# A change to a kernel

A Trainium2 kernel in Tile. Each change is traced through the code before it is run; then its result is given, and at the end why.

## The inputs

From the reference program:

~~~python
D_MODEL = 1024
BATCH = 1
SEQ = 2048
DEPTH = 1
MLSTM_HEADS = 4
MLSTM_HEAD_DIM = 128
MLSTM_WIDTH = MLSTM_HEADS * MLSTM_HEAD_DIM
MLSTM_CHUNK = 128
N_GATES = 4 * MLSTM_HEADS
MLA_HEADS = 4
QK_NOPE = 128
QK_ROPE = 64
V_HEAD = 128
Q_LORA = 256
KV_LORA = 128
MLA_WIDTH = MLA_HEADS * V_HEAD
Q_BLOCK = 128
ROPE_THETA = 10000.0
D_MIX = MLSTM_WIDTH + MLA_WIDTH
OFF_Q = 0
OFF_K = OFF_Q + MLSTM_WIDTH
OFF_V = OFF_K + MLSTM_WIDTH
OFF_O = OFF_V + MLSTM_WIDTH
OFF_G = OFF_O + MLSTM_WIDTH
OFF_CQ = OFF_G + N_GATES
OFF_CKV = OFF_CQ + Q_LORA
OFF_KR = OFF_CKV + KV_LORA
IN_COLS = OFF_KR + QK_ROPE
D_FF = 2816
CONV_WIDTH = 3
PLE_DIM = 256
EPS = 1e-6
kernel_name = 'hybrid_mlstm_mla_convffn_block'
_drawn_inputs = setup_inputs
def setup_inputs(seed: int = 0) -> dict:
    key = jax.random.key(seed)
    ks = jax.random.split(key, 24)
    f32 = jnp.float32
    def nrm(k, shape, scale):
        return jax.random.normal(k, shape, f32) * scale
    def gain(k, shape):
        return 1.0 + 0.02 * jax.random.normal(k, shape, f32)
    gate_i = nrm(ks[4], (DEPTH, 2, MLSTM_HEADS), 0.1)
    gate_f = jnp.linspace(3.0, 6.0, MLSTM_HEADS, dtype=f32) + nrm(ks[5], (DEPTH, 2, MLSTM_HEADS), 0.1)
    b_gates = jnp.stack([gate_i, gate_f], axis=2).reshape(DEPTH, N_GATES)
    return {
        'x': nrm(ks[0], (BATCH, SEQ, D_MODEL), 1.0),
        'p': nrm(ks[1], (DEPTH, BATCH, SEQ, PLE_DIM), 1.0),
        'ln_mix_g': gain(ks[2], (DEPTH, D_MODEL)),
        'w_in': nrm(ks[3], (DEPTH, D_MODEL, IN_COLS), D_MODEL ** -0.5),
        'b_gates': b_gates,
        'conv_qk_w': nrm(ks[6], (DEPTH, CONV_WIDTH, 2 * MLSTM_WIDTH), CONV_WIDTH ** -0.5),
        'conv_qk_b': nrm(ks[7], (DEPTH, 2 * MLSTM_WIDTH), 0.02),
        'mlstm_norm_g': gain(ks[8], (DEPTH, MLSTM_WIDTH)),
        'q_norm_g': gain(ks[9], (DEPTH, Q_LORA)),
        'w_uq': nrm(ks[10], (DEPTH, Q_LORA, MLA_HEADS * (QK_NOPE + QK_ROPE)), Q_LORA ** -0.5),
        'kv_norm_g': gain(ks[11], (DEPTH, KV_LORA)),
        'w_ukv': nrm(ks[12], (DEPTH, KV_LORA, MLA_HEADS * (QK_NOPE + V_HEAD)), KV_LORA ** -0.5),
        'w_out': nrm(ks[13], (DEPTH, D_MIX, D_MODEL), D_MIX ** -0.5),
        'ln_ffn_g': gain(ks[14], (DEPTH, D_MODEL)),
        'w_up': nrm(ks[15], (DEPTH, D_MODEL, 2 * D_FF), D_MODEL ** -0.5),
        'conv_ffn_w': nrm(ks[16], (DEPTH, CONV_WIDTH, 2 * D_FF), CONV_WIDTH ** -0.5),
        'conv_ffn_b': nrm(ks[17], (DEPTH, 2 * D_FF), 0.02),
        'w_down': nrm(ks[18], (DEPTH, D_FF, D_MODEL), D_FF ** -0.5),
        'ple_norm_g': gain(ks[19], (DEPTH, D_MODEL)),
        'w_ple_gate': nrm(ks[20], (DEPTH, D_MODEL, D_MODEL), D_MODEL ** -0.5),
        'w_ple_proj': nrm(ks[21], (DEPTH, PLE_DIM, D_MODEL), PLE_DIM ** -0.5),
        'ple_post_g': gain(ks[22], (DEPTH, D_MODEL)),
        'final_g': gain(ks[23], (D_MODEL,)),
    }
def setup_inputs(seed=0):
    import zlib
    import numpy as np
    out = dict(_drawn_inputs(seed))
    spreads = {}
    factors = {'ln_mix_g': 4.211,
     'conv_qk_b': 64.0,
     'mlstm_norm_g': 31.963,
     'q_norm_g': 8.0,
     'kv_norm_g': 8.0,
     'ln_ffn_g': 4.344,
     'conv_ffn_b': 4.432,
     'ple_norm_g': 64.0,
     'ple_post_g': 56.512,
     'final_g': 8.462}
    for name, (base, spread) in spreads.items():
        noise = np.random.default_rng([zlib.crc32(name.encode()), seed]).standard_normal(out[name].shape)
        drawn = base * np.exp(spread * noise) if base else spread * noise
        out[name] = __import__('jax').numpy.asarray(drawn.astype(out[name].dtype))
    for name, factor in factors.items():
        out[name] = (out[name] * factor).astype(out[name].dtype)
    return out
~~~

## The kernel

This version passes the check below. Parts that the changes do not touch are left out, as marked.

~~~python
from contextlib import ExitStack
import itertools
from itertools import chain
import concourse.bass as bass
import concourse.tile as tile
from concourse import mybir
from concourse.masks import make_identity
from concourse._compat import with_exitstack
F32 = mybir.dt.float32
F32R = mybir.dt.float32r
BF16 = mybir.dt.bfloat16
AF = mybir.ActivationFunctionType
# ... lines 13 to 16 left out
P = 128
S = 2048
D = 1024
KT = D // P
NT = S // P
NH = 4
W_IN_COLS = 2512
OFF_K = 512
OFF_V = 1024
OFF_O = 1536
OFF_R = 2048
NREST = W_IN_COLS - OFF_R
DFF = 2816
NC2 = DFF // P
# ... lines 31 to 37 stand in the diff
def pause(n):
    for _ in range(n):
        yield
def _f(ap):
    return ap.bitcast(F32)
def _rot(kind, idx):
    idx = list(idx)
# ... lines 45 to 48 left out
class Block:
    def __init__(self, ctx, tc, d):
# ... lines 51 to 54 left out
        self.cst = ctx.enter_context(tc.tile_pool(name="cst", bufs=1))
        self.sm1 = ctx.enter_context(tc.tile_pool(name="sm1", bufs=1))
# ... lines 57 to 59 left out
        self.ident = self.cst.tile([P, P], F32, name="ident")
        make_identity(nc, self.ident)
        self.nhalf = self.cst.tile([P, 8], F32, name="nhalf")
        nc.vector.memset(self.nhalf, -0.5)
        self.gt = self.cst.tile([P, 16, 16], F32, name="gt")
        self.raw, self.ops, self.p1tag = {}, {}, None
# ... lines 66 to 73 left out
        self.wo_d = dt([NH, P, D], F32, name="wo_d")
# ... lines 75 to 77 left out
        self.r_d = dt([S], F32, name="r_d")
# ... lines 79 to 88 left out
    def at(self, tag, shape, dt=F32, name=None):
        pool = {"x": self.px, "w": self.pw}.get(tag[0], self.place)
        return pool.tile(shape, dt, name=name or f"pl_{tag}", tag=tag)
    def stat(self, n, name):
        t = self.smp.tile([P, 1 if n == 1 else 8], F32, name=name, tag="c1" if n == 1 else "c8")
        return t[:, 0:n]
    def split(self, src, hi, lo, act=True, sub=None):
        nc = self.nc
        if act:
            nc.scalar.copy(hi, src)
        else:
            nc.vector.tensor_copy(hi, src)
        (sub or nc.vector).tensor_tensor(lo, src, _f(hi), op=ALU.subtract)
    def split_g(self, src, g, hi, lo):
        nc = self.nc
        nc.scalar.activation(hi, src, AF.Copy, scale=g)
        nc.vector.scalar_tensor_tensor(lo, src, g, _f(hi), op0=ALU.mult, op1=ALU.subtract)
    def mm3(self, out, lh, ll, rh, rl, first, last, more=False):
# ... lines 107 to 109 left out
        mm(out, lh, rh, start=False, stop=last)
    def rsq(self, ssq, n, inv, r=None):
        nc = self.nc
        t = self.stat(n, "rsm")
        nc.gpsimd.tensor_scalar(t, ssq, inv, EPS, op0=ALU.mult, op1=ALU.add)
        r = self.stat(n, "rsr") if r is None else r
        nc.gpsimd.tensor_tensor(r, t, self.nhalf[:, :n], op=ALU.pow)
        return r
    def row_bcast(self, tile_, ap, n):
        self.nc.sync.dma_start(tile_, ap.unsqueeze(0).broadcast_to([P, n]))
        return tile_
    def run(self, out):
# ... lines 122 to 126 left out
        pools(left, "left", ("sc", 4))
        pools(right, "right", ("tr", 2), ("pv", 1), ("ml", 1))
# ... lines 129 to 136 left out
        left.close()
    def bank(self, shape=None, name="bk"):
        return self.psc.tile(shape or [P, 512], F32, name=name, tag="sc")
    def tbank(self, shape=None, name="tb"):
        return self.ptr.tile(shape or [P, 4, P], F32, name=name, tag="tr")
    def in_proj(self):
# ... lines 143 to 148 stand in the diff
            x = xs.pop(st)
            for kt in range(KT):
                self.mm3(ps[:, :NREST], x[:, 0, kt], x[:, 1, kt], ws[kt][:, 0, :NREST], ws[kt][:, 1, :NREST],
                         kt == 0, kt == KT - 1)
            return ps
# ... lines 154 to 178 stand in the diff
                if kt % 2 == 0:
                    raws.append(self.at(f"w{8 + kt // 2}", [P, 2, 512], name="wraw"))
                xr.append(self.at(f"t{kt}", [P, 512], name="x_c"))
                if kt < 2:
                    nc.sync.dma_start(raws[0][:, kt, :NREST], w_in[0, :, kt, OFF_R:OFF_R + NREST])
                    if kt == 0:
                        nc.scalar.dma_start(gcol, d["g_turned"])
# ... lines 186 to 188 left out
            ps = [self.bank() for _ in range(4)]
            acc = self.at("u2", [P, 512], name="x_a")
            for kt in range(KT):
# ... lines 192 to 195 left out
                self.split_g(raws[kt // 2][:, kt % 2, :NREST], gcol[:, kt:kt + 1], w[:, 0, :NREST], w[:, 1, :NREST])
                self.split(xr[kt], x[:, 0], x[:, 1])
                ws.append(w)
                for n, (a, e) in enumerate(((0, 0), (1, 0), (0, 1))):
                    for st in range(4):
                        nc.tensor.matmul(ps[st][:, :NREST], x[:, a, st * P:(st + 1) * P], w[:, e, :NREST],
                                         start=kt == 0 and n == 0, stop=kt == KT - 1 and n == 2)
                if kt:
                    sq = self.at(f"u{kt % 2}", [P, 512], name="x_q")
                    nc.scalar.activation(sq, xr[kt], AF.Square)
                    tt(acc, acc, sq, op=ALU.add)
# ... lines 207 to 214 stand in the diff
            rs = self.at(f"t{st % 2}", [P, 448], name="rs")
            nc.scalar.activation(rs, ps[:, 16:NREST], AF.Copy, scale=rx)
            sc = self.at(next(srot), [P, 6, 32], name="sc6")
            nc.sync.dma_start(sc[:, 0:2], d["rope"][st * P:(st + 1) * P])
            nn = self.at(f"t{2 + st % 3}", [P, 512], name="nn")
            ssq = self.stat(2, "ssq2")
# ... lines 221 to 243 stand in the diff
        ones = self.cst.tile([P, 4], F32, name="ones")
        nc.vector.memset(ones, 1.0)
# ... lines 246 to 252 stand in the diff
        def vo_load(k):
            r = vraw[k] = self.at(f"x{(4, 5, 8, 9)[k]}", [P, 4, 512], name="vr")
            for i in range(2):
                kt = k + 4 * i
                nc.sync.dma_start(r[:, 2 * i:2 * i + 2].rearrange("p a b -> p (a b)"),
                                  d["w_in"][0, kt * P:(kt + 1) * P, OFF_V:OFF_V + 1024])
        def vo_place(n, k):
            x = self.OPX[n][k // 2]
            if x not in vplaces:
                vplaces[x] = self.at(f"x{x}", [P, 2, 2, SB], F32R, "op")
            vo[n][k] = vplaces[x][:, k % 2, 0], vplaces[x][:, k % 2, 1]
            return vo[n][k]
        def vo_sums():
            for k in range(4):
                r0, r1, r2, r3 = [vraw[k][:, i] for i in range(4)]
                g1, g2 = gcol[:, k:k + 1], gcol[:, k + 4:k + 5]
                nc.scalar.activation(r0, r0, AF.Copy, scale=g1)
                self.split(r0, *vo_place("B11", k))
                yield
                stt(r1, r1, g1, r0, op0=ALU.mult, op1=ALU.subtract)
                self.split(r1, *vo_place("T1", k))
                yield
                stt(r1, r3, g2, r1, op0=ALU.mult, op1=ALU.subtract)
                self.split(r1, *vo_place("T2", k))
                yield
                tt(r0, r1, r0, op=ALU.subtract)
                yield
        def vo_late():
# ... lines 281 to 294 stand in the diff
                yield
            for k in range(4):
                self.split_g(b22[k // 2][:, k % 2], gcol[:, k + 4:k + 5], *vo_place("B22", k))
                yield
        def load_pair(p):
            raw = []
            for e, tag in enumerate(("w12", "w13", "w0", "w1")[p % 2 * 2:p % 2 * 2 + 2]):
# ... lines 302 to 370 stand in the diff
            pass
        def prod(out, w, x, more=False):
            n = 0
            for a, lo in ((0, 0), (1, 0), (0, 1)):
                for k in range(4):
                    nc.tensor.matmul(out, w[a][:, k * P:(k + 1) * P], vo[x][k][lo], start=not more and n == 0,
                                     stop=n == 11, skip_group_check=more)
                    n += 1
        def values(st, ps):
            t = self.at(("t5", "w7")[st % 2], [P, 512], name="vo")
            nc.vector.tensor_scalar(t, ps, rcol[:, st:st + 1], None, op0=ALU.mult)
            nc.sync.dma_start(self.v_d[st], t)
        def opens(st, t):
            nc.scalar.activation(t, t, AF.Sigmoid, scale=rcol[:, st:st + 1])
            tt(t, t, go, op=ALU.mult)
            nc.sync.dma_start(self.o_d[st], t)
        def rest_y(s):
            prod(s.y, s.ops["A22"], "T4", True)
            values(2 * s.p + 1, s.y)
        def rest_z(s):
            prod(s.z, s.ops["S4"], "B22", True)
            tt(s.c12, s.c12, s.z, op=ALU.add)
            opens(2 * s.p, s.c12)
        xh, xl = [[None] * 2 for _ in range(4)], [[None] * 2 for _ in range(4)]
        qrot = _rot("w", (13, 3, 4))
        def load_qx(c, f):
            hi, lo = [self.at(f"x{4 * c + 2 * f + e}", [P, 4, 512], F32R, f"x{'hl'[e]}{c}{f}") for e in range(2)]
            xh[c][f], xl[c][f] = hi, lo
            for i in range(2):
                ks = slice(2 * i, 2 * i + 2)
                raw = self.at(next(qrot), [P, 2, 512], name="qxr")
                nc.sync.dma_start(raw, d["x_turned"][:, 4 * f + 2 * i:4 * f + 2 * i + 2, c * 512:(c + 1) * 512])
                self.split(raw, hi[:, ks], lo[:, ks])
        urot, wrot = _rot("u", (0, 1, 2)), _rot("w", (10, 11, 6, 9))
        def load_qk(j):
            raw = self.at("w12", [P, KT, P], name="wraw")
            nc.sync.dma_start(raw, d["w_in"][0, :, j * P:(j + 1) * P].rearrange("(k p) c -> p k c", p=P))
            out = []
            for f in range(2):
                w = self.at(next(wrot), [P, 4, 2, P], F32R, "wqk")
                for k in range(4):
                    kt = 4 * f + k
                    self.split_g(raw[:, kt], gcol[:, kt:kt + 1], w[:, k, 0], w[:, k, 1])
# ... lines 414 to 421 stand in the diff
            s.z = self.tbank([P, 512], name="voz")
            if p < 2:
                nc.tensor.matmul(s.y, s.ops["A11"][0][:, 0:P], vo["B11"][0][0], start=True, stop=True)
            prod(x, s.ops["A11"], "B11")
            nc.scalar.copy(s.y, x)
            if p == last:
                load_qx(0, 0)
            prod(s.z, s.ops["S1"], "T1")
            s.p5 = self.at(("t3", "t2")[p % 2], [P, SB], name="p5")
# ... lines 431 to 438 stand in the diff
            if p == last:
                load_qx(1, 1)
# ... lines 441 to 465 stand in the diff
        load_qx(2, 1)
        for _ in gates:
            pass
        self.npair = -1
        H = S // 2
        side = chain(self.absorb(), self.q_up())
# ... lines 472 to 478 stand in the diff
        def block(j, c, bank):
            ws, h = wqk[j], c // 2
            if (j, h) not in us:
                u = us[j, h] = self.at(next(urot), [P, H + 2], name="u")
                e = h * (H + 1)
                nc.vector.memset(u[:, e:e + 1], 0.0)
            ps = bank()
            for kt in range(KT):
                f, k = divmod(kt, 4)
                self.mm3(ps, ws[f][:, k, 0], ws[f][:, k, 1], xh[c][f][:, k, :], xl[c][f][:, k, :],
                         kt == 0, kt == KT - 1)
                if kt % 2 and kt < KT - 1:
# ... lines 491 to 501 left out
        def taps(j, c):
            t = self.at(next(trot), [P, 512], name="ct")
            uu, o = us[j, c // 2], (c % 2) * 512
            nc.scalar.activation(t, uu[:, o:o + 512], AF.Identity, bias=cwt[:, 3, j:j + 1], scale=cwt[:, 0, j:j + 1])
            for tap in (1, 2):
                nc.vector.scalar_tensor_tensor(t, uu[:, o + tap:o + tap + 512], cwt[:, tap, j:j + 1], t,
# ... lines 508 to 515 left out
        with self.tc.manual_schedule(engines={mybir.EngineType.PE}):
# ... lines 517 to 598 left out
    def split_kv(self, raws, quarters):
        for i in quarters:
# ... lines 601 to 608 left out
            for e in range(2):
                sl = slice((i % 2) * 1024 + e * 512, (i % 2) * 1024 + e * 512 + 512)
                self.split(raws[i % 2][:, e * 512:e * 512 + 512], hi[:, sl], lo[:, sl])
    def absorb(self):
# ... lines 613 to 616 left out
        uk, uv = [self.at(("t4", "t5")[i], [P, NH, P], name="ukvt") for i in range(2)]
        for i, t in enumerate((uk, uv)):
            nc.sync.dma_start(t, d["w_ukv_turned"][:, i])
        self.wqr = []
        for kt in range(2):
            r = self.at(("w13", "w4")[kt], [P, 768], name="wqr")
            nc.sync.dma_start(r, d["w_uq"][0, kt * P:(kt + 1) * P, :])
            self.wqr.append(r)
        def load(h):
            r = self.at("w8", [P, D], name="wor")
# ... lines 627 to 629 left out
        yield from pause(3)
        for kt in range(2):
            ps = self.gbank([P, NH, P])
            for h in range(NH):
                mm(ps[:, h], uq[:, h, kt * P:(kt + 1) * P], uk[:, h], start=True, stop=True)
            nc.scalar.copy(self.wqr[kt].rearrange("p (h c) -> p h c", h=NH)[:, :, 0:P], ps)
            yield
        for h in range(NH):
            wh, wl = [self.at(t, [P, D], F32R, "woa") for t in ("w5", "w7")]
            self.split(raw, wh, wl)
            if h + 1 < NH:
# ... lines 641 to 647 stand in the diff
                self.mm3(ps, us[:, 0], us[:, 1], wh[:, fs], wl[:, fs], True, True)
                o = self.at(("t6", "w2")[hf], [P, 512], name="woo")
                nc.scalar.copy(o, ps)
                nc.sync.dma_start(self.wo_d[h, :, fs], o)
            yield
    def q_up(self):
        nc, d = self.nc, self.d
        wq = []
        for kt in range(2):
            w = [self.at(("w3", "w5", "w7", "w2")[2 * kt + i], [P, 768], F32R, "wq") for i in range(2)]
            self.split(self.wqr[kt], w[0], w[1])
            wq.append(w)
        rw = lambda kt, i: wq[kt][i].rearrange("p (h c) -> p h c", h=NH)[:, :, P:192]
        def load(c):
            raw = self.at("t4", [P, 2, 256], name="qraw")
# ... lines 663 to 665 left out
        for _ in range(3):
            yield
        for c in range(8):
            sl = slice(c * 256, (c + 1) * 256)
            cc = self.at("w8", [P, 2, 2, 256], F32R, "cq")
            self.split(raw, cc[:, 0], cc[:, 1])
# ... lines 672 to 680 left out
            for t in range(2):
# ... lines 682 to 688 left out
                tt = self.at("t5", [P, 4, NH, 32], name="qtt")
# ... lines 690 to 698 left out
                for i in range(2):
                    h = 2 * t + i
                    ws = slice(h * 192, h * 192 + P)
# ... lines 702 to 716 left out
    def gates(self):
# ... lines 718 to 726 left out
        V = nc.vector
# ... lines 728 to 750 left out
        pt = pbank()
# ... lines 752 to 774 left out
        pt = self.pml.tile([P, 2, 16], F32, name="gps", tag="ml")
        nc.tensor.matmul(pt, sel, mg, start=True, stop=True)
        rr = self.sm1.tile([P, 2, 16], F32, name="rr")
# ... lines 778 to 784 left out
        pt = self.pml.tile([P, 16], F32, name="gps", tag="ml")
# ... lines 786 to 789 left out
        pt = pbank()
# ... lines 791 to 797 left out
        nc.scalar.activation(em, em, AF.Exp, scale=-1.0)
# ... lines 799 to 815 left out
        pt = pbank()
        nc.tensor.transpose(pt, sb, self.ident)
        V.tensor_copy(cols["s"], pt)
    def mlstm(self):
# ... lines 820 to 871 left out
        for c in range(NT):
# ... lines 873 to 878 left out
            rows = []
# ... lines 880 to 908 left out
            sc = mbank([P, NH, P])
# ... lines 910 to 914 left out
            cst = [cf, cb]
# ... lines 916 to 943 left out
            ssq = self.stat(4, "dsq")
# ... lines 945 to 957 left out
    def attend_begin(self):
# ... lines 959 to 995 left out
        def expo(s, kb):
            if kb % 2 == 0:
                s.pe = self.at(next(prot), [P, 2, 512], name="pe")
            nc.scalar.activation(s.pe[:, kb % 2], s.banks[kb], AF.Exp, bias=s.nm, scale=ASCALE,
                                 accum_out=s.rs[:, kb:kb + 1])
# ... lines 1001 to 1005 left out
        self.steps = load_q, split_q, score_bank, start, soft, expo
# ... lines 1007 to 1020 left out
    def attend(self, side):
# ... lines 1022 to 1036 left out
        def pv(w, half):
            h, pr, pts = w.h, w.pr, w.pts
            if half == 0:
                w.ps = self.ppv.tile([P, 2, 256], F32, name="ppv", tag="pv")
# ... lines 1041 to 1054 left out
        order = "s0 E1 . s1 E2 . . t0 . s2 . E3 . t1 . s3 . . X e0 t2 . . t3 V . .".split()
        ends = "E1 t0 . E2 t1 . E3 t2 . t3 V . . . . . . . . .".split()
        rate = SIDE / (len(seq) * order.count("."))
        due = [0.0]
# ... lines 1059 to 1064 left out
        def sums(half):
# ... lines 1066 to 1073 left out
        self.o, last, self.orot = o, len(seq) - 1, _rot("t", range(6))
        for i, (h, qt) in enumerate(seq):
# ... lines 1076 to 1081 left out
            if i == last - 1:
                late = self.split_ops(("T2", "B21", "T3", "T4", "B22"))
# ... lines 1084 to 1121 left out
        for _ in side:
# ... lines 1123 to 1125 left out
        for _ in late:
            pass
    def opening(self, o):
        o.load(-8)
        ops, prep = self.split_ops(("B11", "T1")), chain(self.prep_a(-8), self.prep_b(-8))
        next(ops)
        yield from pause(3)
        for n, _ in enumerate(ops):
# ... lines 1134 to 1139 left out
        for _ in prep:
# ... lines 1141 to 1159 left out
    def osums(self):
        tt = self.nc.vector.tensor_tensor
# ... lines 1162 to 1177 left out
        self.cw = []
# ... lines 1179 to 1183 left out
    def ffn_taps(self, bank):
# ... lines 1185 to 1188 left out
        for a, cw in enumerate(self.cw):
            pc = bank[:, a * P:a * P + nct]
# ... lines 1191 to 1198 left out
    NUP = 2 * NC2
# ... lines 1200 to 1202 left out
    def sums(self):
# ... lines 1204 to 1210 left out
        kt = 8 * g + k + i // 2 * self.BLOCKS[3 + g][2]
        return self.d["w_down"][0, kt * P:(kt + 1) * P, i % 2 * SB:i % 2 * SB + SB]
    def sum4(self, src, dst, k=0, gain=None):
# ... lines 1214 to 1221 left out
        tt = nc.vector.tensor_tensor
        tt(t1, b12, b11, op=ALU.subtract)
        if gain:
            stt = nc.vector.scalar_tensor_tensor
# ... lines 1226 to 1241 left out
        kt = k + i // 2 * 4
# ... lines 1243 to 1283 left out
        for _ in range(n):
# ... lines 1285 to 1287 left out
        (blk, n, k), raw, _ = self.loaded.pop(0)
# ... lines 1289 to 1319 left out
    def down_load(self, i):
        nc = self.nc
        g, pr = divmod(i - self.NUP, 8)
# ... lines 1323 to 1334 left out
    def down_out(self, i, which=(0, 1)):
        g, pr = divmod(i - self.NUP, 8)
# ... lines 1337 to 1343 left out
        self.npair = getattr(self, "npair", -1) + 1
# ... lines 1345 to 1354 left out
        for _ in chain(self.prep_a(i), self.prep_b(i)):
            pass
    def prep_a(self, i):
        nc = self.nc
        tt = nc.vector.tensor_tensor
# ... lines 1360 to 1366 left out
        ops = self.ops[i] = {}
# ... lines 1368 to 1386 left out
    def prep_b(self, i):
        nc = self.nc
        tt = nc.vector.tensor_tensor
        b = i // NC2 if 0 <= i < self.NUP else 0
        flat = lambda t: t.rearrange("p k c -> p (k c)")
        raw, ops = self.raw.pop(i), self.ops[i]
        sg = raw[3] if b else flat(raw[0])
        if not b:
            sv, n = flat(raw[1]), sg.shape[1]
            lo, hi = slice(0, n // 2), slice(n // 2, n)
            tt(sg[:, lo], sv[:, hi], sg[:, lo], op=ALU.subtract)
            tt(sg[:, hi], sg[:, hi], sg[:, lo], op=ALU.subtract)
            yield
        ops["S2"], ops["S4"] = self.up_pair(sg)
        if 0 <= i < NC2:
            nc.sync.dma_start(self.s_d[i, 1], sg)
        yield
    def stream(self, out):
        nc = self.nc
        tt = nc.vector.tensor_tensor
        add = lambda o, a, b: tt(o, a, b, op=ALU.add)
# ... lines 1408 to 1411 left out
        class Pair:
            pass
        def prod(out, w, x, more=False, cols=slice(0, SB)):
            wh, wl = w
            ops = self.xop[x]
            first, last = not more, len(ops) - 1
            for a, lo in ((wh, 0), (wl, 0), (wh, 1)):
                for k, parts in enumerate(ops):
                    nc.tensor.matmul(out, a[:, k * P:(k + 1) * P], parts[lo][:, cols], start=first,
                                     stop=lo == 1 and k == last, skip_group_check=more)
                    first = False
        def rest_y(s):
            prod(s.y, s.ops["A22"], "T4", True)
            if s.acc:
                add(s.o[1][:, L], s.o[1][:, L], s.y)
                if s.out:
                    first.done(s, 1)
                    return
                nc.sync.dma_start(self.h2_d[2 * s.pr + 1], s.o[1])
                if s.i >= gate.first - 8:
                    gate.factor(s.o[1], 2 * s.pr + 1)
            elif s.gate:
                gate.part(s, 1, 0, s.y)
            else:
                nc.scalar.copy(s.uv[:, 2:2 + SB], s.y)
        def rest_z(s):
            prod(s.z, s.ops["S4"], "B22", True)
            if s.acc:
                add(s.o[0][:, H], s.o[0][:, H], s.z)
                if s.out:
                    first.done(s, 0)
                    return
                nc.sync.dma_start(self.h2_d[2 * s.pr], s.o[0])
                if s.i >= gate.first - 8:
                    gate.factor(s.o[0], 2 * s.pr)
            elif s.gate:
                add(s.c12, s.c12, s.z)
                gate.part(s, 0, 1, s.c12)
            else:
                add(s.ug[:, 2 + SB:2 + 2 * SB], s.ug[:, 2 + SB:2 + 2 * SB], s.z)
# ... lines 1452 to 1489 left out
        prev, n = None, blocks[-1][0] + blocks[-1][1]
        sums, wsums = self.sums(), chain(*[self.wsums(g) for g in range(3)])
        steps = {**{c: sums for c in (6, 9, 12, 15)}, **{NC2 + c: wsums for c in range(4, 15)}}
# ... lines 1493 to 1497 left out
        for i in range(blocks[0][0], n):
# ... lines 1499 to 1504 left out
            def side(at):
                bank = prev.spare if at % 2 and prev else s.spare
# ... lines 1507 to 1601 left out
            prev = s
        ET = mybir.EngineType
        with self.tc.manual_schedule(engines={ET.PE, ET.DVE, ET.Activation}):
# ... lines 1605 to 1620 left out
class Out:
    def __init__(self, b):
        self.b, self.nc, self.d = b, b.nc, b.d
        self.rot, self.tiles, self.next, self.norm = _rot("", ("w11", "u2", "u0", "u1", "w7")), None, [], {}
        self.parts = {}
    def tile(self, i, e):
        return i + 8 + 4 * e if i < -4 else 2 * i + 16 + e
    def load(self, i):
        b = self.b
        raw, self.rb = [], []
        for e in range(2):
            c = self.tile(i, e)
            raw.append(b.at(("w12", "w13", "w0", "w1")[i % 2 * 2 + e], [P, KT, P], name="yr"))
            self.nc.sync.dma_start(raw[e], b.y_d[c])
            self.rb.append(b.row_bcast(b.at(f"t{6 + e}", [P, SB], name="rb"), b.ri_d[c].rearrange("h t -> (h t)"), SB))
        b.raw[i] = raw
    def scale(self, i, e):
        a = self.b.raw[i][e][:, 4:8].rearrange("p h t -> p (h t)")
        self.nc.vector.tensor_tensor(a, a, self.rb[e], op=ALU.mult)
    def load_x(self, i, e):
        c = self.tile(i, e)
        t = self.b.at(next(self.rot), [P, D], name="xt")
        self.nc.sync.dma_start(t, self.d["x"][0, c * P:(c + 1) * P, :])
        if e == 0:
            self.next = [t]
            self.tiles = self.tiles or self.next
        else:
            self.tiles.append(t)
    def done(self, s, e):
        b, nc, t = self.b, self.nc, s.o[e]
        nc.sync.dma_start(b.h1_d[self.tile(s.i, e)], t)
        ssq = b.stat(2, "nt_s")
        for f in range(2):
            nc.scalar.activation(b.at("s2", [P, SB], BF16, "junk"), t[:, f * SB:f * SB + SB], AF.Square,
                                 accum_out=ssq[:, f:f + 1])
        s1 = b.stat(1, "nt_t")
        nc.gpsimd.tensor_tensor(s1, ssq[:, 0:1], ssq[:, 1:2], op=ALU.add)
# ... lines 1658 to 1664 stand in the diff
        xo = b.at(f"t{4 + f if i > -5 else 2 * e + f}", [P, 4, P], name="nt_o")
        pt = bank.rearrange("p (k t) -> p k t", t=P)
        for j in range(4):
            kt = f * 4 + j
            nc.tensor.transpose(pt[:, j], t[:, kt * P:(kt + 1) * P], b.ident)
        if i > -5:
            nc.scalar.copy(xo, pt)
        else:
            for j in range(4):
                nc.scalar.activation(xo[:, j], pt[:, j], AF.Copy, scale=b.g2[0][:, f * 4 + j:f * 4 + j + 1])
            self.parts[f, e] = xo
        nc.sync.dma_start(b.x2_d[:, f * 4:f * 4 + 4, c * P:(c + 1) * P], xo)
    def sum(self, i, n):
        b, p = self.b, self.parts
        o, x, y = ((p[0, 1], p[0, 1], p[0, 0]), (p[1, 1], p[1, 1], p[0, 1]), (p[0, 0], p[1, 1], p[0, 0]),
                   (p[1, 0], p[1, 0], p[1, 1]))[n]
        self.nc.vector.tensor_tensor(o, x, y, op=ALU.subtract)
        self.nc.sync.dma_start(b.t_d[0, n, :, :, (i + 8) * P:(i + 9) * P], o)
    def beside(self, s, at, bank):
# ... lines 1684 to 1693 stand in the diff
            for n in ((0,), (1,), (2, 3))[at - 4]:
                self.sum(i - 2, n)
        if (i, at) == (-8, 1):
            self.load(-7)
        if i < 0 and at == 5:
            self.load_x(i, 1)
            (self.load if i < -2 else b.up_load)(i + 2)
        if i < -1 and at == 6:
            self.load_x(i + 1, 0)
        if i < 0 and at == 7:
            self.tiles = self.next
        if (i, at) == (-7, 7):
            b.load_taps()
        if (i, at) == (-5, 6):
            b.ffn_taps(bank)
class Gate:
    def __init__(self, b, out):
# ... lines 1711 to 1713 left out
        self.late = self.whole = None
        self.hrot, self.pjrot = _rot("", ("u0", "w1", "u1", "u2")), _rot("", ("w11", "t6", "t7"))
# ... lines 1716 to 1719 left out
    def prep_p(self, st):
        b = self.b
        pt = b.at(f"s{st % 2}", [P, 2, P], name="p_t")
        self.nc.sync.dma_start(pt, self.d["p_turned"][:, :, st * P:(st + 1) * P])
        ph = b.at(f"t{4 + st % 2}", [P, 2, 2, P], F32R, "ph")
        b.split(pt, ph[:, 0], ph[:, 1])
        return ph
    def load_weights(self):
        raw = self.raw = self.b.at("x3", [P, 2, D], name="pwr")
# ... lines 1729 to 1747 left out
        nc.scalar.activation(o, ps, AF.Square, accum_out=self.ssq[:, f:f + 1])
# ... lines 1749 to 1760 left out
    def factor(self, h, st):
        b = self.b
        ssq = b.stat(1, "nt_s")
        self.nc.scalar.activation(b.at("t6", [P, D], BF16, "junk"), h, AF.Square, accum_out=ssq)
        b.rsq(ssq, 1, 1.0 / D, self.rn[:, st:st + 1])
    def turn(self, i, e, f, ps):
        b, nc = self.b, self.nc
        if f == 0:
            self.raws.setdefault(i, []).append(b.at(f"w{12 + e}", [P, KT, P], name="gwr"))
        pt, h = ps.rearrange("p (k t) -> p k t", t=P), self.ha[2 * (i - self.first) + e]
        for j in range(4):
            kt = f * 4 + j
            nc.tensor.transpose(pt[:, j], h[:, kt * P:(kt + 1) * P], b.ident)
        nc.scalar.copy(self.raws[i][e][:, f * 4:f * 4 + 4], pt)
        if e and f:
            b.raw[i] = self.raws.pop(i)
    def load_pj(self):
        for st, f in itertools.islice(self.quarters, 1):
# ... lines 1779 to 1785 left out
    def part(self, s, e, f, c, final=True):
        b, nc = self.b, self.nc
        st = 2 * s.pr + e
# ... lines 1789 to 1791 left out
        nc.scalar.activation(g, c, AF.Sigmoid, scale=self.rn[:, st:st + 1])
# ... lines 1793 to 1800 left out
        self.late = s, e, f, h
# ... lines 1802 to 1821 left out
        st = 2 * s.pr + e
# ... lines 1823 to 1826 left out
    def last(self, s, cols, ps):
        b, nc = self.b, self.nc
        st, h, pj, c = NT - 1, s.h[1], self.pj[0][2], cols.start // (SB // 2)
# ... lines 1830 to 1844 left out
    def square_half(self, s, c):
        b, nc = self.b, self.nc
        cols = slice(c * SB // 2, (c + 1) * SB // 2)
        nc.scalar.activation(b.at("s2", [P, SB], BF16, "junk")[:, cols], s.h[1][:, cols], AF.Square, scale=1.0 / 32.0,
                             accum_out=s.ends[:, c:c + 1])
# ... lines 1850 to 1858 left out
        st, h = NT - 1, s.h[1]
# ... lines 1860 to 1920 left out
def kernel(**inputs):
# ... lines 1922 to 1929 left out
    turned = lambda a: _np.ascontiguousarray(a.T.reshape(-1, P, S).transpose(1, 0, 2))
# ... lines 1931 to 1946 left out
~~~

## The check

Each version is built for the chip and then run in the instruction-level simulator with its race detector on. The run must end, and the outputs must be finite and agree with the reference within bounds. A version can fail by a data race, a semaphore race, a deadlock, NaN or inf, wrong values, a read of memory that it has not written, or a refusal by the build. The simulator fills memory that was never written with NaN and refuses most reads of bytes that still belong to an earlier tile. Tile gives a tile its slot at its first write; tiles of one tag take their slots in the order in which the code first writes them, while other ready work may be reordered; a deadlock over slots is found when the kernel is built. The race detector takes semaphore waits and drains, with what follows from them, as order. Queue order serves between TensorE's matmuls and transposes, except in the row-tile case below; on another engine it does not order a compute instruction's write after an earlier compute instruction's read, whatever the distance. It also counts as data races, when nothing orders them, two engines on one PSUM bank and 32-partition quadrant, reads included; two matmuls from different row tiles of one tiling mode into one bank and quadrant; and two Pool instructions in which different Q7 cores both read or both write the same 16 partitions, the cores being counted from each operand's start partition. A wait on an engine's compute instruction covers its earlier compute instructions. Most reads of SBUF or PSUM bytes last written under another tensor's name are refused, padding included.

## Change 1, to the kernel above

~~~diff
--- before.py
+++ after.py
@@ -31,7 +31,7 @@
 PLE = 256
 EPS = 1e-6
 SB = 512
-LAG_T, LAG_R = 1, 2
+LAG_T = 1
 SIDE = 668
 KSCALE = 128.0 ** -0.5
 ASCALE = 192.0 ** -0.5
@@ -143,6 +143,7 @@
         nc, d = self.nc, self.d
         tt, stt = nc.vector.tensor_tensor, nc.vector.scalar_tensor_tensor
         rrot, trot, srot = _rot("w", (8, 9, 11)), _rot("t", (0, 1, 3, 2)), _rot("s", range(3))
+        urot = chain((f"{u}" for _ in range(5) for u in ("u0", "u1", "t7")), ("u0", "u1"))
         w_in = d["w_in"][0].rearrange("(a b p) c -> a p b c", b=2, p=P)
         def nat(st):
             ps = self.tbank([P, 512]) if st < 6 else self.bank()
@@ -154,25 +155,16 @@
         def load_x(st):
             t = xq[st] = self.at(next(rrot), [P, KT, P], name="x_t")
             nc.sync.dma_start(t, d["x_turned"][:, :, st * P:(st + 1) * P])
-        def inv_rms(st, parts):
-            n = len(parts)
-            ps = self.pml.tile([P, n, 4], F32, name="ssp", tag="ml")
-            for i, ops in enumerate(parts):
-                for k, p in enumerate(ops):
-                    nc.tensor.matmul(ps[:, i], p, ones, start=k == 0, stop=k == len(ops) - 1)
-            t = self.stat(n, "rsm")
-            nc.vector.tensor_scalar(t, ps[:, :, 0], 1.0 / D, EPS, op0=ALU.mult, op1=ALU.add)
-            nc.gpsimd.tensor_tensor(rcol[:, st:st + n], t, self.nhalf[:, :n], op=ALU.pow)
-        def ssq_x(st, x_t):
-            sq = self.at("u2" if st % 2 or st > 13 else "w10", [P, KT, P], name="x_sq")
-            nc.scalar.activation(sq, x_t, AF.Square)
-            ss = self.at("t7", [P, 4, P], name="x_ss")
-            tt(ss, sq[:, 0:4], sq[:, 4:8], op=ALU.add)
-            tt(ss[:, 0:2], ss[:, 0:2], ss[:, 2:4], op=ALU.add)
-            inv_rms(st, [(ss[:, 0], ss[:, 1])])
-        def split_x(st, x_t):
+        def load_rows(st):
+            t = rows[st] = self.at("u2" if st % 2 else "w10", [P, D], name="x_n")
+            nc.sync.dma_start(t, d["x"][0, st * P:(st + 1) * P, :])
+        def square(st):
+            t, ss = rows.pop(st), self.stat(1, "x_ss")
+            nc.scalar.activation(t, t, AF.Square, accum_out=ss)
+            self.rsq(ss, 1, 1.0 / D, rcol[:, st:st + 1])
+        def split_x(st):
             x = xs[st] = self.at(f"x{(12, 13, 14, 15, 12, 13, 14, 15, 10, 11, 14, 15)[st - 4]}", [P, 2, KT, P], F32R, "xs")
-            self.split(x_t, x[:, 0], x[:, 1])
+            self.split(xq.pop(st), x[:, 0], x[:, 1])
         def first_block():
             raws, xr = [], []
             for kt in range(KT):
@@ -207,8 +199,8 @@
                 else:
                     nc.scalar.activation(acc, xr[0], AF.Square)
             return ps, acc
-        def rest(st, ps):
-            rx = rcol[:, st:st + 1]
+        def rest(st):
+            ps, rx = done.pop(st), rcol[:, st:st + 1]
             for i, o in ((0, st), (8, NT - 1 - st)):
                 nc.vector.scalar_tensor_tensor(self.gt[:, i:i + 8, o], ps[:, i:i + 8], rx, bg[:, i:i + 8],
                                                op0=ALU.mult, op1=ALU.add)
@@ -221,23 +213,29 @@
             nc.scalar.activation(nn[:, 0:256], rs[:, 0:256], AF.Square, scale=1.0 / 16.0, accum_out=ssq[:, 0:1])
             nc.scalar.activation(nn[:, 256:384], rs[:, 256:384], AF.Square, accum_out=ssq[:, 1:2])
             nc.gpsimd.tensor_scalar(ssq[:, 1:2], ssq[:, 1:2], 1.0 / 128, None, op0=ALU.mult)
-            r = self.rsq(ssq, 2, 1.0)
-            nc.vector.scalar_tensor_tensor(nn[:, 0:256], rs[:, 0:256], r[:, 0:1], gn[:, 0:256], op0=ALU.mult, op1=ALU.mult)
-            nc.vector.scalar_tensor_tensor(nn[:, 256:384], rs[:, 256:384], r[:, 1:2], gn[:, 256:384], op0=ALU.mult, op1=ALU.mult)
+            part.append((st, rs, sc, nn, self.rsq(ssq, 2, 1.0)))
+        def normed():
+            st, rs, sc, nn, r = part.pop(0)
+            x12 = rs[:, 384:448].rearrange("p (a c) -> p a c", a=2)
+            for a in range(2):
+                tt(sc[:, 2 + 2 * a:4 + 2 * a], x12, sc[:, a:a + 1].broadcast_to([P, 2, 32]), op=ALU.mult)
+            tt(nn[:, 384:416], sc[:, 2], sc[:, 5], op=ALU.subtract)
+            tt(nn[:, 416:448], sc[:, 3], sc[:, 4], op=ALU.add)
+            nc.vector.tensor_copy(nn[:, 448:512], nn[:, 384:448])
+            stt(nn[:, 0:256], rs[:, 0:256], r[:, 0:1], gn[:, 0:256], op0=ALU.mult, op1=ALU.mult)
+            stt(nn[:, 256:384], rs[:, 256:384], r[:, 1:2], gn[:, 256:384], op0=ALU.mult, op1=ALU.mult)
             nc.sync.dma_start(self.vv_d[:, st], nn[:, 256:384])
-            turn, x12 = nc.gpsimd.tensor_tensor, rs[:, 384:448].rearrange("p (a c) -> p a c", a=2)
-            for a in range(2):
-                turn(sc[:, 2 + 2 * a:4 + 2 * a], x12, sc[:, a:a + 1].broadcast_to([P, 2, 32]), op=ALU.mult)
-            turn(nn[:, 384:416], sc[:, 2], sc[:, 5], op=ALU.subtract)
-            turn(nn[:, 416:448], sc[:, 3], sc[:, 4], op=ALU.add)
-            nc.gpsimd.tensor_copy(nn[:, 448:512], nn[:, 384:448])
-            return nn
-        def turn_rest(st, nn):
+            full.append((st, nn))
+        def turn_rest():
+            st, nn = full.pop(0)
             pt = self.ppv.tile([P, 4, P], F32, name="rtp", tag="pv")
             for j in range(4):
                 nc.tensor.transpose(pt[:, j, :], nn[:, j * P:(j + 1) * P], self.ident)
-            rt = self.at(f"u{st % 2}", [P, 4, P], name="rt")
-            nc.scalar.copy(rt, pt)
+            turned.append((st, pt))
+        def take_turned(act=False):
+            st, pt = turned.pop(0)
+            rt = self.at(next(urot), [P, 4, P], name="rt")
+            (nc.scalar.copy if act else nc.vector.tensor_copy)(rt, pt)
             nc.sync.dma_start(self.rest_d[:, :, st * P:(st + 1) * P], rt)
         gcol = self.cst.tile([P, KT], F32, name="gcol")
         rcol = self.cst.tile([P, NT], F32, name="rcol")
@@ -246,7 +244,7 @@
         warm = self.stat(1, "warm")
         nc.scalar.activation(warm, self.nhalf[:, 0:1], AF.Copy, scale=2.0)
         wp = self.pml.tile([P, P], F32, name="warm", tag="ml")
-        nq, xq, xs, done, ws = {}, {}, {}, {}, []
+        xq, xs, rows, done, ws, part, full, turned = {}, {}, {}, {}, [], [], [], []
         ET = mybir.EngineType
         vo = {n: [None] * 4 for n in self.OPX}
         vraw, vplaces = {}, {}
@@ -281,14 +279,15 @@
             for k in range(4):
                 self.split_g(vraw[k][:, 2], gcol[:, k + 4:k + 5], *vo_place("B21", k))
                 yield
+            for k in range(4):
+                self.split(vraw[k][:, 0], *vo_place("T3", k))
+                yield
             t4 = [self.at(f"w{12 + i}", [P, 2, SB], name="vt4") for i in range(2)]
             b22 = [self.at(("w11", "u2")[i], [P, 2, SB], name="vb22") for i in range(2)]
             for k in range(4):
-                r, t = vraw[k], t4[k // 2][:, k % 2]
                 kt = k + 4
                 nc.sync.dma_start(b22[k // 2][:, k % 2], d["w_in"][0, kt * P:(kt + 1) * P, OFF_O:OFF_O + 512])
-                self.split(r[:, 0], *vo_place("T3", k))
-                stt(t, r[:, 2], gcol[:, kt:kt + 1], r[:, 1], op0=ALU.mult, op1=ALU.subtract)
+                stt(t4[k // 2][:, k % 2], vraw[k][:, 2], gcol[:, kt:kt + 1], vraw[k][:, 1], op0=ALU.mult, op1=ALU.subtract)
                 yield
             for k in range(4):
                 self.split(t4[k // 2][:, k % 2], *vo_place("T4", k))
@@ -302,69 +301,71 @@
                 raw.append(self.at(tag, [P, KT, P], name="xr"))
                 nc.sync.dma_start(raw[e], d["x_turned"][:, :, (2 * p + e) * P:(2 * p + e + 1) * P])
             self.raw[VO + p] = raw
-        def finish(st):
-            if 0 <= st < NT:
-                nq[st] = rest(st, done.pop(st))
-            if 0 <= st - LAG_R < NT:
-                turn_rest(st - LAG_R, nq.pop(st - LAG_R))
-        with self.tc.manual_schedule(engines={ET.PE, ET.DVE, ET.Activation}):
+        def some(steps, n):
+            for _ in range(n):
+                next(steps)
+        order = {ET.PE, ET.DVE, ET.Activation}
+        VO, self.npair = 1000, 2
+        sums, late = vo_sums(), vo_late()
+        take = {4: (0,), 5: (1, 2), 6: (3,), 7: (4, 5), 8: (6,), 9: (7, 8), **{st: (st - 1,) for st in range(10, NT)}}
+        with self.tc.manual_schedule(engines=order):
             for _ in range(8):
                 nc.tensor.matmul(wp, self.ident, self.ident, start=True, stop=True)
             ps, acc = first_block()
-        done.update(enumerate(ps))
-        for st in (4, 5):
-            load_x(st)
-        gn = self.at("t5", [P, 384], name="gn")
-        self.row_bcast(gn[:, 0:256], d["q_norm_g"][0], 256)
-        self.row_bcast(gn[:, 256:384], d["kv_norm_g"][0], 128)
-        bg = self.row_bcast(self.cst.tile([P, 16], F32, name="bg"), d["b_gates"][0], 16)
-        for st in (4, 5):
-            split_x(st, xq[st])
-        with self.tc.manual_schedule(engines={ET.PE}):
-            done[4] = nat(4)
-            inv_rms(0, [(acc[:, st * P:(st + 1) * P],) for st in range(4)])
-        VO, self.npair = 1000, 2
-        sums, late = vo_sums(), vo_late()
-        prep = None
-        for st in range(4, NT):
-            if st + 2 < NT:
-                load_x(st + 2)
-            if st in (5, 7, 9, 11):
-                vo_load(st // 2 - 2)
-            if st == 12:
-                load_pair(0)
-            if st > 4:
+            done.update(enumerate(ps))
+            load_x(4)
+            load_x(5)
+            load_rows(4)
+            gn = self.at("t5", [P, 384], name="gn")
+            self.row_bcast(gn[:, 0:256], d["q_norm_g"][0], 256)
+            self.row_bcast(gn[:, 256:384], d["kv_norm_g"][0], 128)
+            bg = self.row_bcast(self.cst.tile([P, 16], F32, name="bg"), d["b_gates"][0], 16)
+            load_x(6)
+            split_x(4)
+            split_x(5)
+            ps = self.pml.tile([P, 4, 4], F32, name="ssp", tag="ml")
+            for st in range(4):
+                nc.tensor.matmul(ps[:, st], acc[:, st * P:(st + 1) * P], ones, start=True, stop=True)
+            t = self.stat(4, "rsm")
+            nc.vector.tensor_scalar(t, ps[:, :, 0], 1.0 / D, EPS, op0=ALU.mult, op1=ALU.add)
+            nc.gpsimd.tensor_tensor(rcol[:, 0:4], t, self.nhalf[:, :4], op=ALU.pow)
+            load_rows(5)
+            for st in range(4, NT):
+                if len(full) > 1:
+                    turn_rest()
+                    take_turned()
                 done[st] = nat(st)
-            ssq_x(st, xq.pop(st))
-            if st + 2 < NT:
-                split_x(st + 2, xq[st + 2])
-            for i in ((0, 1), (2,), (3,), (4,), (5,))[st - 4] if st < 9 else (st - 3,):
-                finish(i)
-            for _ in range(2 * (st > 6)):
-                next(sums, None)
-            if st == 14:
-                prep = chain(self.prep_a(VO), self.prep_b(VO))
-            if st > 13:
-                for _ in range(2):
-                    next(late)
-                    next(prep)
-        for _ in chain(sums, prep):
-            pass
-        pr = self.pml.tile([NT, P], F32, name="rrp", tag="ml")
-        nc.tensor.transpose(pr, rcol, self.ident)
-        rr = self.at(next(srot), [NT, P], name="rr")
-        nc.vector.tensor_copy(rr, pr)
-        nc.sync.dma_start(self.r_d.rearrange("(t p) -> t p", p=P), rr)
-        for st in range(NT - 3, NT + 2):
-            finish(st)
-        load_pair(1)
-        cw = self.at(next(srot), [32, P], name="cw")
-        nc.sync.dma_start(cw[0:24], d["conv_qk_w"][0].rearrange("t (j p) -> (t j) p", p=P))
-        nc.sync.dma_start(cw[24:32], d["conv_qk_b"][0].rearrange("(j p) -> j p", p=P))
-        pc = self.tbank([P, 32])
-        nc.tensor.transpose(pc, cw, self.ident[:32, :32])
-        cwt = self.cst.tile([P, 4, 8], F32, name="cwt")
-        nc.vector.tensor_copy(cwt.rearrange("p a b -> p (a b)"), pc)
+                if st + 2 < NT:
+                    split_x(st + 2)
+                if st + 3 < NT:
+                    load_x(st + 3)
+                if turned:
+                    take_turned()
+                for _ in range(len(part)):
+                    normed()
+                for i in take[st]:
+                    rest(i)
+                square(st)
+                if st + 2 < NT:
+                    load_rows(st + 2)
+                if st in (4, 6, 8, 10):
+                    vo_load(st // 2 - 2)
+                some(sums, {6: 1, 7: 1, 9: 1, 15: 1}.get(st, 2 if st > 7 else 0))
+                if 10 < st < 15:
+                    some(late, 1)
+                if st == 11:
+                    load_pair(0)
+                if st == 14:
+                    prep = chain(self.prep_a(VO), self.prep_b(VO))
+                    some(prep, 1)
+                if st == 15:
+                    some(prep, 3)
+                if full:
+                    turn_rest()
+            load_pair(1)
+            cw = self.at(next(srot), [32, P], name="cw")
+            nc.sync.dma_start(cw[0:24], d["conv_qk_w"][0].rearrange("t (j p) -> (t j) p", p=P))
+            nc.sync.dma_start(cw[24:32], d["conv_qk_b"][0].rearrange("(j p) -> j p", p=P))
         go = self.row_bcast(self.at("t6", [P, 512], name="go"), d["mlstm_norm_g"][0], 512)
         gates = self.gates()
         class Pair:
@@ -414,8 +415,58 @@
                 out.append(w)
             return out
         us, wqk = {}, {}
-        prev, last = None, NT // 2 - 1
-        for p in range(NT // 2):
+        last = NT // 2 - 1
+        with self.tc.manual_schedule(engines=order):
+            s = Pair()
+            s.p, s.ops = 0, self.ops[VO]
+            x, s.y = [self.bank(name=f"vo{n}") for n in "xy"]
+            s.z = self.tbank([P, 512], name="voz")
+            nc.tensor.matmul(s.y, s.ops["A11"][0][:, 0:P], vo["B11"][0][0], start=True, stop=True)
+            prod(x, s.ops["A11"], "B11")
+            some(prep, 2)
+            self.ops.pop(VO)
+            take_turned(True)
+            rest(15)
+            normed()
+            turn_rest()
+            nc.scalar.copy(s.y, x)
+            some(late, 1)
+            take_turned(True)
+            prod(s.z, s.ops["S1"], "T1")
+            normed()
+            turn_rest()
+            some(late, 1)
+            pr = self.pml.tile([NT, P], F32, name="rrp", tag="ml")
+            nc.tensor.transpose(pr, rcol, self.ident)
+            s.p5 = self.at("t3", [P, SB], name="p5")
+            nc.scalar.copy(s.p5, s.z)
+            take_turned(True)
+            rr = self.at(next(srot), [NT, P], name="rr")
+            nc.vector.tensor_copy(rr, pr)
+            nc.sync.dma_start(self.r_d.rearrange("(t p) -> t p", p=P), rr)
+            prod(s.y, s.ops["S2"], "T2", True)
+            some(late, 2)
+            s.c12 = self.at("t0", [P, SB], name="c12")
+            nc.scalar.copy(s.c12, s.y)
+            prod(x, s.ops["A12"], "B21", True)
+            pc = self.ppv.tile([P, 32], F32, name="rtp", tag="pv")
+            nc.tensor.transpose(pc, cw, self.ident[:32, :32])
+            prep = chain(self.prep_a(VO + 1), self.prep_b(VO + 1))
+            some(prep, 1)
+            values(0, x)
+            cwt = self.cst.tile([P, 4, 8], F32, name="cwt")
+            nc.vector.tensor_copy(cwt.rearrange("p a b -> p (a b)"), pc)
+            some(prep, 3)
+            prod(s.y, s.ops["S3"], "T3", True)
+            some(late, 2)
+            tt(s.p5, s.p5, s.y, op=ALU.add)
+            some(late, 4)
+            opens(1, s.p5)
+            some(late, 2)
+            some(prep, 2)
+            load_pair(2)
+        prev = s
+        for p in range(1, NT // 2):
             s = Pair()
             s.p, s.ops = p, self.ops.pop(VO + p)
             x, s.y = [self.bank(name=f"vo{n}") for n in "xy"]
@@ -431,8 +482,10 @@
             nc.scalar.copy(s.p5, s.z)
             if p == last:
                 load_qx(0, 1)
-            if prev:
-                rest_y(prev)
+            rest_y(prev)
+            if p == 1:
+                for _ in late:
+                    pass
             prod(s.y, s.ops["S2"], "T2", True)
             s.c12 = self.at(("t0", "t1")[p % 2], [P, SB], name="c12")
             nc.scalar.copy(s.c12, s.y)
@@ -441,25 +494,17 @@
                 wqk[0] = load_qk(0)
             else:
                 self.up_prep(VO + p + 1)
-            if 0 < p < last - 1:
+            if p < last - 1:
                 load_pair(p + 2)
-            if p == 0:
-                for _ in range(4):
-                    next(late)
             prod(x, s.ops["A12"], "B21", True)
             values(2 * p, x)
-            if prev:
-                rest_z(prev)
+            rest_z(prev)
             if p == last:
                 load_qx(3, 0)
-            if p == 0:
-                for _ in late:
-                    pass
-                load_pair(2)
             prod(s.y, s.ops["S3"], "T3", True)
             tt(s.p5, s.p5, s.y, op=ALU.add)
             opens(2 * p + 1, s.p5)
-            for _ in range(4 * (p > 0)):
+            for _ in range(4):
                 next(gates, None)
             prev = s
         load_qx(3, 1)
@@ -472,7 +517,7 @@
         rrow = [self.row_bcast(self.at(f"w{i}", [P, H], name="rrow"), self.r_d[i * H:(i + 1) * H], H) for i in range(2)]
         due, made = [-11.0], set()
         def pump():
-            due[0] += 1.12
+            due[0] += 1.16
             while due[0] >= 1:
                 next(side, None)
                 due[0] -= 1
@@ -641,7 +686,7 @@
                 raw = load(h + 1)
             us = self.at(f"s{h % 2}", [P, 2, P], F32R, "uvs")
             self.split(uv[:, h], us[:, 0], us[:, 1])
-            yield from pause(3 if h else 2)
+            yield from pause(4 if h else 2)
             for hf in range(2):
                 fs = slice(hf * 512, hf * 512 + 512)
                 ps = self.gbank()
@@ -1658,7 +1703,7 @@
         self.norm[s.i, e] = t, b.rsq(s1, 1, 1.0 / D)
     def scaled(self, i, e):
         t, r = self.norm[i, e]
-        self.nc.scalar.activation(t, t, AF.Copy, scale=r)
+        self.nc.gpsimd.tensor_scalar(t, t, r, None, op0=ALU.mult)
     def turn(self, i, e, f, bank):
         b, nc = self.b, self.nc
         t, c = self.norm[i, e][0], self.tile(i, e)
@@ -1684,10 +1729,8 @@
         b, i = self.b, s.i
         if i > 1:
             return
-        if at == 7 and -8 <= i - 1 < 0:
-            self.scaled(i - 1, 1)
-        if at == 1 and -8 <= i - 2 < 0:
-            self.scaled(i - 2, 0)
+        if at in (5, 7) and -8 <= i - 1 < 0:
+            self.scaled(i - 1, int(at == 5))
         if 0 < at < 5 and -8 <= i - 2 < 0:
             self.turn(i - 2, *((1, 0), (1, 1), (0, 0), (0, 1))[at - 1], bank)
         if -8 <= i - 2 < -4 and 3 < at < 7:
~~~

### Trace

1. Hunks in order.
- `LAG_R` goes.
- `urot`, a chain of tags u0, u1, t7, enters `in_proj`.
- `inv_rms` and `ssq_x` become `load_rows`/`square` (tags u2 and w10, rows of `x`, `rcol`). `split_x` pops `xq`.
- `rest` now ends in `part.append`. `normed` (DVE) moves an entry to `full`. `turn_rest` (PE, tag "pv") moves it to `turned`. `take_turned` copies and stores to `rest_d`.
- `vo_late` is reordered into B21, T3, T4 sums, T4 splits, B22.
- The main loop gets a manual order over PE, DVE and Activation, and a `take` table.
- Pair 0 is written out by hand, and the loop over pairs starts at 1.
- `pump` runs at 1.16, and `absorb` pauses 4.
- `scaled` moves to Pool and to positions 5 and 7.

2. `LAG_R` was used by `finish`, which is removed. `nq` is gone with its users. The names close.

3. Row statistics. `load_rows(4)` takes w10 after the raws of `first_block`, and `load_rows(5)` takes u2 after the four matmuls that read `acc`. In the loop `square(st)` pops the tile before `load_rows(st + 2)` writes the same tag. Each `rest(i)` needs `rcol[:, i]`: among the closest cases are `rest(8)` at st 9 after `square(8)`, `rest(14)` at st 15 after `square(14)`, and `rest(15)` in pair 0 after `square(15)`. Rows 0 to 3 come from the `rcol[:, 0:4]` write before the loop.

4. x tiles. The tags rotate w8, w9, w11: 4 on w8, 5 on w9, 6 on w11. At st 4 `load_x(7)` returns to w8, whose only reader `split_x(4)` is already written. At st 5 `load_x(8)` returns to w9 after `split_x(5)`. The last load is 15 at st 12, and `split_x(15)` comes at st 13. No tile is missed.

5. Banks of "sc" (4) and "tr" (2). `first_block` holds four sc banks; `nat(4)` and `nat(5)` use tr. `nat(6)` wants sc with rests 0, 1, 2 already written. `nat(9)` finds only 7 and 8 held. Pair 0 finds only 15 in sc and adds `x` and `s.y`, three of four. `s.z` takes tr, free since `rest(4)` and `rest(5)`.

6. `urot` is a closure name, and `urot, wrot = _rot("u", (0, 1, 2)), ...` rebinds it before pair 0. Does that break a take? The three takes of pair 0 then use u0, u1, u2. The third, on u2, is written before `b22[1]` (also u2) gets its first DMA, at T4 k=2. `block` then starts again at u0. It is odd, but harmless.

7. Late steps: 20 in total, four per group. st 11 to 14 take 4 (B21). Pair 0 takes 1+1+2 (T3 complete before `prod(s.y, s.ops["S3"], "T3", True)`), then 2+4+2 (T4 sums and splits). B22 is drained at p == 1, before `rest_z(prev)`. `rest_y(prev)` needs only T4. `t4` takes w12 and w13 after all six prep steps on pair 0's raws, and `load_pair(2)` follows the T4 splits.

8. `some` uses a bare `next`. Prep gets 1+3+2 = 6 steps. `prep_b` has two yields here, so `prep_a` must give at least four; its lines are left out. `self.ops.pop(VO)` comes after step 6, so the `self.ops[i]` lookup in `prep_b` is served if `prep_a` has four or five. That stays unseen.

9. Sums: st 6 gives 1, 7 gives 1, 8 gives 2, 9 gives 1, 10 to 14 give 2 each, 15 gives 1: 16 in total, which matches four yields times four. It closes exactly.

10. The queue part/full/turned, by hand. Every value of st from 4 to 15 may turn at the head (`if len(full) > 1`) and at the end (`if full`).
- st 4: rest 0; full [].
- st 5: normed 0, rests 1 and 2, end turns 0; full [].
- st 6: take 0, normed 1 and 2, rest 3, turns 1; full [2].
- st 7: head has length 1, so nothing. Take 1, normed 3, rests 4 and 5, turns 2; full [3].
- st 8: head nothing. Take 2, normed 4 and 5, turns 3; full [4, 5].
- st 9: head turns 4 and takes 3, later takes 4; normed 6, rests 7 and 8, turns 5; full [6].
- st 10: take 5, normed 7 and 8, turns 6; full [7, 8].
- st 11: head turns 7 and takes 6, later takes 7; normed 9, turns 8; full [9].
- st 12: normed 10, turns 9. st 13: normed 11, turns 10. st 14: normed 12, turns 11. Each leaves one.
- st 15: take 11, normed 13, rest 14, turns 12; full [13], turned [12], part [14].

11. At st 9 the head writes a second "pv" tile (one slot) before `take_turned` reads the first. Is that a cycle? PE waits for the DVE copy of 3. That copy needs only the transpose of 3, and nothing before it on DVE waits on the transpose of 4. It resolves.

12. Pair 0 continues from turned [12], full [13], part [14].
- `take_turned(True)` stores 12; `rest(15)` makes part [14, 15]; `normed()` handles 14, full [13, 14]; `turn_rest()` turns 13.
- `take_turned(True)` stores 13; `normed()` handles 15, full [14, 15]; `turn_rest()` turns 14.
- `take_turned(True)` stores 14.

No further call follows. The loop for p >= 1 prints no `turn_rest` or `take_turned`, and every new line is in the diff. Entry 15 stays in `full`.

13. Recount. Ends at st 5 to 15 are 11 turns, heads are 2 (st 9 and 11), and pair 0 has 2: 15 turns for 16 row tiles. The takes are also 15. Head turns would be needed three times, and st 7 is the one that the length test skips. So `self.rest_d[:, :, st * P:(st + 1) * P]` is never written for st = 15, columns 1920 to 2047.

14. Who reads them? The load in `q_up` sits in left-out lines, but its loop `for c in range(8)` with `sl = slice(c * 256, (c + 1) * 256)` covers all 2048 positions, and trip 7 covers 1792 to 2047. `rest_d` carries the normalised cq, ckv and rotated kr that attention needs for every row. The old code stored all 16 (`finish` up to NT + 1), so the consumer expects 16.

15. `scaled` on Pool: `t` and `r` are SBUF tiles, multiplied by a [P, 1] scalar, which is legal without PSUM. The positions serve e=1 at 5 and e=0 at 7, before the turns at 1 to 4 of the next pair. `pump` and `pause` shift pacing only; slot effects there lie in unseen lines.

16. Weighing: the certain fault, on every schedule, is the missing last block of `rest_d`. It is met when the attention side loads positions 1920 to 2047, before any output is compared. Memory never written is filled with NaN, so NaN is the alternative label; the event itself is a read of unwritten DRAM. The `prep_a` yield count and pacing are only possible faults. The forecast is a failure by a read of memory that was never written.

Verdict before the run: it reads memory that it has not written, or goes out of bounds (chance of passing: 5 in 100).

### Result

The version produced NaN or inf.

~~~text
NonfiniteError: rest_d_86 has 32768 nan elements, 50%
~~~

## Trying a fix

Steps 12 to 14 found it. In `rest_d_86`, 32768 elements are 128 partitions x 2 x 128 columns: half of a `[P, 2, 256]` load, likely trip 7 of `q_up`, lacking row tile 15. One more turn and take is needed; at st 15's head, pair 0 keeps its three takes.

~~~diff
--- before.py
+++ after.py
@@ -332,5 +332,5 @@
             load_rows(5)
             for st in range(4, NT):
-                if len(full) > 1:
+                if len(full) > 1 or st == NT - 1:
                     turn_rest()
                     take_turned()
~~~

At st 15 the head turns 12 and takes 11; the later take stores 12 and the end turns 13. Pair 0 then stores 13, 14 and 15, leaving all queues empty. The loop draws 13 of 17 tags, and `block` still starts at u0. The head repeats the single-slot "pv" pattern of st 9 and 11, so a new cycle is unlikely. Faults in left-out lines, hidden until now by the NaN, remain the main risk. Chance of passing: 77 in 100.

The patched version passed the check.

The run confirms that what is read of `rest_d` is now written and that the added head turn at st 15 causes no deadlock in the build or in the simulator; the patched version was not run on a chip. The patch cures the fault and keeps the whole change. At st 15, tile 12's transposes, which wait for the copy of 11, now stand before `nat(15)` on TensorE. That the load is `q_up`'s trip 7 rests on left-out lines.

## Why change 1 failed

The deciding rule comes from the code: each column of `rest_d` that is read must first be stored, and only `take_turned` stores one, so every row tile has to leave all three queues. Before the change `finish`, called up to `NT + 1`, drained the lag of `LAG_R`. A chip would be harmed too: by the code the scratch columns would hold leftover bytes, so attention would use wrong rows (not run).

The trace in hindsight. The cause was right, but the verdict of a refused unwritten read was not: the check reported NaN, which step 16 had named only as the alternative. Steps 10, 12 and 13 decided it, and the 15 turns recount correctly.

Step 13 is false in "st 7 is the one that the length test skips". The head meets a length of one at seven trips (st 7, 8, 10, 12, 13, 14, 15). The patched version does make three head turns, at st 9, 11 and 15, but nothing in the code requires the missing turn to be a head turn: any later `turn_rest` and `take_turned` for tile 15 would have served the count.

Steps 8, 14 and 15 rested partly on left-out lines. The 50% supports step 14's reading of trip 7. The first run already settles step 8's doubt about bare `next`, since the build got past those calls, and the pass settles step 15's pacing in the simulator.

To carry over. When a loop that drained its backlog at the end is replaced by hand-placed pops from several queues, run the queues by hand to the end and check that each stage is called once per row tile and that every queue ends empty.
